# A change to a kernel

A Trainium2 kernel in raw Bass. Each change is traced through the code before it is run; then its result is given, and at the end why.

## The inputs

From the reference program:

~~~python
D_MODEL = 1024
BATCH = 1
SEQ = 512
DEPTH = 1
DEC_BATCH = 8
DEC_SEQ = 1
PAST_LEN = 1024
PAGE_SIZE = 128
HEAD_DIM = 64
POOL_WINDOWS = (2, 4, 8, 16)
POOL_WIDTH = D_MODEL // 4
POOL_GROUP = POOL_WIDTH // len(POOL_WINDOWS)
POOL_STATE = max(POOL_WINDOWS) - 1
NSA_WIDTH = D_MODEL // 2
NSA_HEADS = NSA_WIDTH // HEAD_DIM
NSA_KV_HEADS = 2
NSA_REP = NSA_HEADS // NSA_KV_HEADS
N_BRANCH = 3
CMP_BLOCK = 32
CMP_STRIDE = 16
CMP_HIDDEN = 2 * HEAD_DIM
SEL_BLOCK = 64
SEL_TOPK = 16
CMP_PER_SEL = SEL_BLOCK // CMP_STRIDE
WINDOW = 512
FORCE_BONUS = 1000.0
MEM_LEN = 256
MEM_WIDTH = D_MODEL - POOL_WIDTH - NSA_WIDTH
MEM_HEADS = 4
MEM_HEAD_DIM = MEM_WIDTH // MEM_HEADS
ROPE_DIM = HEAD_DIM // 4
ROPE_THETA = 500000.0
N_EXPERT_GROUPS = 4
EXPERTS_PER_GROUP = 8
TOP_K_INNER = 2
EXPERT_FF = 512
Q_BLOCK = 128
N_KV_SLOTS = 4
NSA_KV_WIDTH = N_BRANCH * 2 * NSA_KV_HEADS * HEAD_DIM
GATE_WIDTH = NSA_HEADS * N_BRANCH
EPS = 1e-6
~~~

The reference program's inputs, by name, type and shape:

~~~text
x_prompt: float32 [1, 512, 1024]
x_sample: float32 [8, 1, 1024]
cache_kv: float32 [1, 80, 128, 4, 2, 64]
cache_win: float32 [1, 8, 512, 2, 2, 64]
state_pool: float32 [1, 8, 15, 256]
cache_mem_kv: float32 [1, 8, 256, 2, 4, 64]
page_table: int32 [8, 8]
mem_prompt: float32 [1, 256, 1024]
g_attn: float32 [1, 1024]
w_in: float32 [1, 1024, 1816]
g_q: float32 [1, 64]
g_k: float32 [1, 3, 64]
pe_cmp: float32 [1, 2, 32, 64]
w_cmp1: float32 [1, 2, 2048, 128]
w_cmp2: float32 [1, 2, 128, 64]
w_pool: float32 [1, 4, 64, 64]
s_pool: float32 [1, 256]
g_mem: float32 [1, 1024]
w_mem_kv: float32 [1, 1024, 512]
g_mq: float32 [1, 64]
g_mk: float32 [1, 64]
g_mix: float32 [1, 1024]
w_out: float32 [1, 1024, 1024]
g_ffn: float32 [1, 1024]
w_router1: float32 [1, 1024, 4]
b_router1: float32 [1, 4]
w_router2: float32 [1, 1024, 4, 8]
b_router2: float32 [1, 4, 8]
w_gate: float32 [1, 4, 8, 1024, 512]
w_up: float32 [1, 4, 8, 1024, 512]
w_down: float32 [1, 4, 8, 512, 1024]
~~~

## The kernel

This version passes the check below. Parts that the changes do not touch are left out, as marked.

~~~python
from contextlib import ExitStack
import concourse.bass as bass
from concourse import mybir
F32 = mybir.dt.float32
BF16 = mybir.dt.bfloat16
I32 = mybir.dt.int32
U32 = mybir.dt.uint32
ALU = mybir.AluOpType
ACT = mybir.ActivationFunctionType
AX = mybir.AxisListType
P = 128
D = 1024
KD = D // P
T = 512
NB = 8
PAST = 1024
PAGE = 128
HD = 64
R, G = 4, 2
H = R * G
MEM = 256
MH = 4
EPS = 1e-6
SCALE = HD ** -0.5
# ... lines 25 to 27 left out
TILES = T // P
ROWS = [P] * TILES + [NB]
# ... lines 30 to 35 stand in the diff
U0, Q0, K0, M0, V0, G0 = 0, 256, 768, 1152, 1408, 1792
# ... lines 37 to 42 stand in the diff
CAP = 64
NTOK = T + NB
# ... lines 45 to 95 left out
        before = ((tout + P - tin < win) & (tout + P - tin > 0)) / np.float32(win)
# ... lines 97 to 130 left out
class Kernel:
    def __init__(self, nc, ins, outs):
        self.nc, self.ins, self.outs = nc, ins, outs
        self.stack = ExitStack()
        self.n_sems, self.stage_sems = 0, []
    def sb(self, name, shape, dt=F32, stack=None):
        return (stack or self.stack).enter_context(self.nc.sbuf_tensor(name, shape, dt))
    def sem(self, name, stack):
        self.n_sems += 1
        s = self.nc.alloc_semaphore(f"{name}_{self.n_sems}")
        if stack is not self.stack:
            self.stage_sems.append(s)
        return s
    def close(self, stage):
        stage.close()
        self.nc.clear_and_free_semaphores(self.stage_sems)
        self.nc.all_engine_barrier()
# ... lines 148 to 153 stand in the diff
        first, sample = 2, 2 + TILES
# ... lines 155 to 171 stand in the diff
        x_in = [S(f"x_in{j}") for j in range(3)]
        dve_step = S("dve_step")
        xn_ready, xT_in_psum, xT_ready, z_in_psum, z_ready = (S(n) for n in (
            "xn_ready", "xT_in_psum", "xT_ready", "z_in_psum", "z_ready"))
        ms_ready, rms_ready, sq_ready, gms_ready, grms_ready, z_done, stored = (S(n) for n in (
# ... lines 177 to 182 stand in the diff
            return memz[:, t, :] if t < first else z[:, t - first, :]
# ... lines 184 to 197 stand in the diff
            sp.dma_start(w_mem[:, :, :], I["w_mem"].rearrange("(p k) n -> p k n", k=KD)).then_inc(wmem_in, 16)
            sp.dma_start(xin[1][0:rows[1], :], xs[1]).then_inc(x_in[1], 16)
            for j in range(4):
                sp.dma_start(early[:, 2 * j:2 * j + 2, :] if j < 3 else late[:, :, :], I["w_in"].rearrange("(p k) n -> p k n", k=KD)[:, 2 * j:2 * j + 2, :]).then_inc(win_in, 16)
                if j == 0:
                    sp.dma_start(g_head[:, :], I["g_head"].partition_broadcast(P)).then_inc(head_in, 16)
                    sp.dma_start(xin[2][0:rows[2], :], xs[2]).then_inc(x_in[2], 16)
            for t in range(3, n_items):
                sp.wait_ge(xn_ready, t - 2)
# ... lines 207 to 222 left out
            for t in range(5):
                r = ROWS[t]
                sp.wait_ge(z_done, first + t + 1)
                if t < TILES:
                    kv, win, at = O["kv_p"], O["win_p"], t * P
                else:
                    kv, win, at = O["kv_s"], None, 0
                dst = kv[at:at + r, :].rearrange("p (b s c) -> p b s c", b=2, s=2)
                sp.dma_start(dst[:, :, 0, :], k3(t, r)[:, 0:2, :]).then_inc(stored, 16)
                sp.dma_start(dst[:, :, 1, :], v3(t, r)[:, 0:2, :]).then_inc(stored, 16)
                if t < TILES:
                    sp.dma_start(win[at:at + r, 0:128], k3(t, r)[:, 2, :]).then_inc(stored, 16)
                    sp.dma_start(win[at:at + r, 128:256], v3(t, r)[:, 2, :]).then_inc(stored, 16)
                else:
                    dst = O["win_s"].rearrange("(b n) c -> b n c", b=NB)[:, T - 1, :]
                    sp.dma_start(dst[:, 0:128], k3(t, r)[:, 2, :]).then_inc(stored, 16)
                    sp.dma_start(dst[:, 128:256], v3(t, r)[:, 2, :]).then_inc(stored, 16)
# ... lines 240 to 248 stand in the diff
            w = (T - 1) * 256
            pool.dma_start(dst[:, 0:w].rearrange("b (a n) -> b a n", a=7), src[:, 256:256 + w].rearrange("b (a n) -> b a n", a=7)).then_inc(self.moved, 16)
# ... lines 251 to 258 stand in the diff
                dve.wait_ge(x_in[t % 3], 16 * (t // 3 + 1))
                if t >= 2:
                    dve.wait_ge(xT_in_psum, t - 1)
                ch.then(nc.vector.tensor_tensor_reduce(xn[0:r, t % 2, :], xin[t % 3][0:r, :], xin[t % 3][0:r, :], 1.0, 0.0,
                                                       ALU.mult, ALU.add, stat[0:r, t, 0:1]))
                nc.vector.tensor_scalar(stat[0:r, t, 1:2], stat[0:r, t, 0:1], 1.0 / D, EPS, ALU.mult, ALU.add).then_inc(ms_ready, 1)
# ... lines 265 to 270 left out
            def heads(t):
                r = rows[t]
                at, n = groups(t)
# ... lines 274 to 300 left out
                nc.vector.tensor_tensor(x2, rot[:, 2, :, :], rot[:, 3, :, :], ALU.add).then_inc(z_done, 1)
            norm(0)
            norm(1)
            for t in range(n_items):
# ... lines 305 to 312 stand in the diff
            def roots(t):
                n = groups(t)[1]
                act.wait_ge(gms_ready, t + 1)
                nc.scalar.activation(gstat[0:rows[t], t, 0:n], gstat[0:rows[t], t, 0:n], ACT.Sqrt).then_inc(grms_ready, 1)
            def take_x(t):
                act.wait_ge(xT_in_psum, t + 1)
                if t >= 2:
                    act.wait_ge(z_in_psum, done(t - 1))
                nc.scalar.copy(xT[:, t % 2, :, 0:rows[t]], pt[:, :, 0:rows[t]]).then_inc(xT_ready, 1)
# ... lines 322 to 324 left out
            for t in range(n_items):
# ... lines 326 to 330 left out
                for a in range(chunks[t]):
                    act.wait_ge(z_in_psum, done(t) + a + 1)
                    dst = memz[:, t, :] if t < first else z[0:r, t - first, a * ZC:(a + 1) * ZC]
                    nc.scalar.copy(dst, in_psum(t, a)).then_inc(z_ready, 1)
                act.wait_ge(z_ready, done(t + 1))
                at, n = groups(t)
                if t >= 2:
# ... lines 338 to 345 stand in the diff
                if t >= 1:
                    pe.wait_ge(xT_ready, t)
                for k in range(KD):
                    ins = nc.tensor.transpose(pt[:, k, 0:r], xn[0:r, t % 2, k:D:KD], self.c(C_ID, r, r))
                ins.then_inc(xT_in_psum, 1)
            def bank_free(t, a):
                if t == first and a < 2:
                    pe.wait_ge(z_ready, a + 1)
                if t > first:
                    pe.wait_ge(z_ready, done(t - 1) + a + 1)
# ... lines 356 to 363 left out
            for t in range(n_items):
# ... lines 365 to 377 left out
                else:
                    for a in range(chunks[t]):
# ... lines 380 to 386 stand in the diff
        if s == NB:
            for c in range(2):
                sp.dma_start(dst[:, c, :, 0:256], self.outs["kv_p"][256 * c:256 * c + 256, 0:256].rearrange("(p t) c -> p t c", t=2)).then_inc(self.kv_in[i % 4], 16)
            return
        src = self.ins["cache_kv"].rearrange("(g p t) c -> g p (t c)", p=64, t=2)
        for pg in range(4):
            at = sp.value_load(self.pages[0:1, bass.ds(s * NB + 4 * hf + pg, 1)], min_val=0, max_val=src.shape[0] - 1)
            half = slice(64 * (pg % 2), 64 * (pg % 2) + 64)
            sp.dma_start(dst[half, pg // 2, :, :].rearrange("p t c -> p (t c)"),
                         src[bass.ds(at, 1), :, :].rearrange("g p c -> (g p) c")).then_inc(self.kv_in[i % 4], 16)
    def half_in(self, eng, i):
        eng.wait_ge(self.kv_in[i % 4], sum(32 if HALVES[j][0] == NB else 64 for j in range(i % 4, i + 1, 4)))
    def stream(self):
        nc, I, O = self.nc, self.ins, self.outs
        st = ExitStack()
# ... lines 402 to 427 stand in the diff
        small_in_psum, q_ready, turned, out_a, out_d, sorted_ = (S(n) for n in (
            "small_in_psum", "q_ready", "turned", "out_a", "out_d", "sorted"))
        hid_in_psum, hx_ready, he_ready, gel_ready, kc_in_psum, vc_in_psum, kc_ready, vc_ready = (S(n) for n in (
            "hid_in_psum", "hx_ready", "he_ready", "gel_ready", "kc_in_psum", "vc_in_psum", "kc_ready", "vc_ready"))
        gate_out, gate_in, gclamp, gexp, gsig = (S(n) for n in ("gate_out", "gate_in", "gclamp", "gexp", "gsig"))
        scored, cs_in_psum, ec, pc, imp_in_psum, es, ps_ready, pT_in_psum, pT_ready, o_in_psum, oT_ready, os_in_psum = (S(n) for n in (
            "scored", "cs_in_psum", "ec", "pc", "imp_in_psum", "es", "ps_ready", "pT_in_psum", "pT_ready", "o_in_psum", "oT_ready", "os_in_psum"))
        ps, z = self.ps, self.z
# ... lines 436 to 442 left out
        slot_of = {s: j % 3 for j, s in enumerate(ORDER)}
# ... lines 444 to 451 left out
        late = self.w_a[:, 2048:6144]
        Vm = [self.w_a[:, at:at + 2048].rearrange("p (b j d) -> p b j d", b=4, j=2) for at in (6144, 0)]
        ssb, swb, smb = late[0:64, 0:1040], late[0:64, 1040:1568], late[0:32, 2400:2656]
        pTw = late[:, 1568:1824].rearrange("p (a b) -> p a b", a=4)
        pTm = late[:, 1824:1888].rearrange("p (a b) -> p a b", a=2)
        pTs = late[:, 1888:2400].rearrange("p (a b) -> p a b", a=8)
        dgn = late[0:64, 2656:2784].rearrange("p (a b) -> p a b", a=2)
        nw = late[0:NB, 2784:2912].rearrange("p (a b) -> p a b", a=2)
# ... lines 460 to 479 stand in the diff
                        src = ps[:, 5, :]
                    nc.vector.tensor_copy(dst, src).then_inc(out_d, 1)
            def gelu(j, q):
                dve.wait_ge(hid_in_psum, 2 * j + q + 1)
# ... lines 484 to 490 stand in the diff
                nc.vector.tensor_tensor(t, t, x, ALU.mult).then_inc(hx_ready, 1)
                dve.wait_ge(he_ready, 2 * j + q + 1)
                nc.vector.scalar_tensor_tensor(x, t, 1.0, x, ALU.add, ALU.mult).then_inc(gel_ready, 1)
            def keep_k(j):
                dve.wait_ge(kc_in_psum, j + 1)
                nc.vector.tensor_copy(kcT[:, 3 * j:3 * j + 3, 0:NC_S], ps[:, 6, 0:3 * NC_S].rearrange("p (s n) -> p s n", s=3)).then_inc(kc_ready, 1)
# ... lines 497 to 508 stand in the diff
                nc.vector.tensor_copy(Q[half, :].rearrange("p (b x) -> p b x", x=72)[:, :, g:g + 2 * R:2],
                                      cmp_[half, 0:32].rearrange("p (r b) -> p b r", r=R))
                for hp in range(2):
                    h = 2 * hp + g
# ... lines 513 to 519 stand in the diff
            def peak(j, rows, src, mark):
                ch.then(nc.vector.tensor_reduce(sst[0:rows, j, 0:1], src, AX.X, ALU.max))
                ch.then(nc.vector.tensor_scalar(sst[0:rows, j, 1:2], sst[0:rows, j, 0:1], -SCALE, None, ALU.mult))
                marks[mark] = ch.n
            def weights(j, rows, probs, gate, mark):
                ch.then(nc.vector.reciprocal(sst[0:rows, j, 3:4], sst[0:rows, j, 2:3]))
# ... lines 526 to 590 left out
            nc.vector.tensor_copy(late[:, 1888:2400], ps[:, 4, :])
# ... lines 592 to 594 left out
            nc.vector.tensor_copy(om, ps[:, 0, :]).then_inc(oT_ready, 1)
# ... lines 596 to 606 stand in the diff
            for b in range(NB):
                sp.dma_start(Vw[:, b, :, :], srcw[b, :, :, 128:256]).then_inc(v_in, 16)
            for u in range(2):
# ... lines 610 to 619 stand in the diff
            nc.gpsimd.memset(imp[:, :, :], 0.0).then_inc(zeroed, 1)
            def sort(i):
                s, hf = HALVES[i]
                self.half_in(pool, i)
# ... lines 624 to 641 stand in the diff
            for i in range(3, 6):
                sort(i)
            pool.wait_ge(gate_out, 16)
            with nc.allow_non_contiguous_dma("192 gates"):
                for b in range(NB):
                    pool.dma_start(g64[H * b:H * b + H, :], self.gate_dram[b].rearrange("(q c) -> c q", q=3)).then_inc(gate_in, 16)
            for i in range(6, len(HALVES)):
# ... lines 649 to 656 stand in the diff
                act.dma_start(winK[:, b % 2, :, :], srcw[b, :, :, 0:128]).then_inc(wk_in[b % 2], 16)
# ... lines 658 to 670 stand in the diff
                    nc.scalar.copy(dst, src).then_inc(out_a, 1)
                if s + 2 < NB:
                    act.wait_ge(turned, first[s] + 8)
                    load(s + 2)
# ... lines 675 to 681 stand in the diff
                tanh(j, 0)
# ... lines 683 to 688 left out
            nc.scalar.activation(smb[:, :], smb[:, :], ACT.Exp, bias=sst[0:32, 1, 1:2], scale=SCALE,
                                 accum_out=sst[0:32, 1, 2:3]).then_inc(es, 1)
            act.wait_ge(steps_d, marks["wmax"])
            nc.scalar.activation(swb[:, 1:513], swb[:, 1:513], ACT.Exp, bias=sst[:, 2, 1:2], scale=SCALE,
                                 accum_out=sst[:, 2, 2:3]).then_inc(es, 1)
            tanh(2, 1)
            act.wait_ge(steps_d, marks["cmax"])
            nc.scalar.activation(scb[:, 0:NC_S], scb[:, 0:NC_S], ACT.Exp, bias=sst[:, 0, 1:2], scale=SCALE,
                                 accum_out=sst[:, 0, 2:3]).then_inc(es, 1)
# ... lines 698 to 709 stand in the diff
                    pe.wait_ge(out_d if n % 2 else out_a, n // 2)
                dst = ps[:, 4 + n % 2, :]
# ... lines 712 to 730 left out
            def small():
                for r in range(R):
                    nc.tensor.transpose(cmp_[:, 8 * r:8 * r + 8], z[0:NB, smp, Q0 + 128 * r:Q0 + 128 * r + 128], ident(NB))
                for j in range(2):
                    nc.tensor.transpose(cmp_[:, 32 + 8 * j:40 + 8 * j], z[0:NB, smp, M0 + 128 * j:M0 + 128 * j + 128], ident(NB))
                for j in range(2):
                    ins = nc.tensor.transpose(cmp_[:, 48 + 8 * j:56 + 8 * j], z[0:NB, smp, K0 + 128 * (j + 1):K0 + 128 * (j + 2)], ident(NB))
                ins.then_inc(small_in_psum, 1)
            def compress(j, q, taps):
                if taps[0] == 0:
                    last = ORDER[3 * j + 2]
                    upto = first[last] + min(4, units[last])
                    pe.wait_ge(out_a, upto // 2)
# ... lines 744 to 756 stand in the diff
            def score(s, part):
                q = Q[:, 64 * s:64 * s + 64]
# ... lines 759 to 767 left out
                elif part == 2:
                    for a in range(2):
                        nc.tensor.matmul(misc[64:96, 128:384], Qm[:, a, 32 * s:32 * s + 32], KmT[:, a, :], **add)
                else:
                    for a in range(2):
                        ins = nc.tensor.matmul(misc[0:64, 64 + a:65 + a], q, kTn[:, a, s:s + 1], **add)
# ... lines 774 to 789 stand in the diff
                    turn(s, u)
                    if before is not None:
                        score(before, u)
                if s == NB:
                    score(before, 2)
# ... lines 795 to 800 stand in the diff
                if j in (4, 7):
# ... lines 802 to 827 left out
            at = lambda b, n: slice(32 * (b % 4), 32 * (b % 4) + n)
# ... lines 829 to 857 left out
            for n, (src, bank, wide) in enumerate(((oa, 4, 128), (om, 5, 256))):
                for c in range(H if n == 0 else MH):
                    for u in range(2):
# ... lines 861 to 866 stand in the diff
        w, RG = self.w_b, 2 * D + 256 + 36
# ... lines 868 to 875 left out
        I, consts_in, wout_in, x_in = self.ins, self.mix_consts_in, self.wout_in, self.x4_in
# ... lines 877 to 886 left out
    def attend(self):
        nc, I, O = self.nc, self.ins, self.outs
        st = ExitStack()
        S = lambda n: self.sem(n, st)
        ps, z, o = self.ps, self.z, self.o
# ... lines 892 to 900 left out
        zb = self.sb("zb2", [1, 512], BF16, stack=st)
        mz_in, gclamp, gexp, steps, zeroed, turned, out_a, out_d = (S(n) for n in (
# ... lines 903 to 919 left out
        block = st.enter_context(nc.Block("attend"))
        @block.sync
        def _(sp):
            for j in range(2):
                sp.dma_start(mz[:, j, :], O["mem_p"][j * P:(j + 1) * P, :]).then_inc(mz_in, 16)
            self.load_mix(sp)
        @block.gpsimd
        def _(pool):
            nc.gpsimd.memset(zb[:, :], 0.0).then_inc(zeroed, 1)
        @block.tensor
        def _(pe):
# ... lines 931 to 982 left out
            def value(u):
# ... lines 984 to 992 left out
                for j in range(2):
# ... lines 994 to 1003 left out
                    else:
                        v = V0 + 128 * (1 if kind == "sel" else 2) + 64 * j
                        for i, r in enumerate(rs):
                            c = 2 * r + j
                            for k in range(t + 1):
                                at = 128 * ((t + 1) * i + k)
# ... lines 1010 to 1030 left out
        def _(dve):
# ... lines 1032 to 1109 left out
        def _(act):
# ... lines 1111 to 1115 left out
            def exp(u):
# ... lines 1117 to 1125 left out
                else:
                    n = shape(u)[0]
                    for i in range(2 * n):
                        ins = nc.scalar.activation(pr[:, i // n, i % n, :], sc[:, i // n, i % n, :], ACT.Exp, bias=stt[:, u % 2, 1, i:i + 1],
                                                   scale=SCALE, accum_out=stt[:, u % 2, 2, i:i + 1])
# ... lines 1131 to 1149 left out
    def mix(self):
        nc, I, O = self.nc, self.ins, self.outs
        st = ExitStack()
        S = lambda n: self.sem(n, st)
        ps, z, o = self.ps, self.z, self.o
# ... lines 1155 to 1163 left out
        junk = self.sb("junk4", [P, 512], stack=st)
# ... lines 1165 to 1175 left out
        stored = [S(f"h_stored{j}") for j in range(2)]
# ... lines 1177 to 1185 left out
        block = st.enter_context(nc.Block("mix"))
        @block.sync
        def _(sp):
            for u in range(3):
                self.load_unit(sp, u)
            sp.wait_ge(u_kept, 2)
            for u in range(6, 8):
                self.load_unit(sp, u)
            for t in range(NT):
                r = ROWS[t]
                if t == NT - 1:
                    sp.wait_ge(h_in_psum, TILES + 4)
                    for u in range(3, 5):
                        self.load_unit(sp, u)
                sp.wait_ge(hn_ready, t + 1)
                sp.dma_start(self.hn_dram[t * P:t * P + r, :], hn[0:r, t % 2, :]).then_inc(stored[t % 2], 16)
                sp.dma_start(O["y"][t * P:t * P + r, :], h[0:r, t % 2, :]).then_inc(stored[t % 2], 16)
                if t + 2 < NT:
                    sp.wait_ge(stored[t % 2], 32 * (t // 2 + 1))
                    sp.dma_start(xin[0:ROWS[t + 2], t % 2, :], I["x"][(t + 2) * P:(t + 2) * P + ROWS[t + 2], :]).then_inc(x_in[t % 2], 16)
            sp.wait_ge(stored[0], 32 * ((NT + 1) // 2))
            sp.wait_ge(stored[1], 32 * (NT // 2))
            sp.wait_ge(l_out, NT)
            self.load_unit(sp, 5)
        @block.gpsimd
        def _(pool):
            nc.gpsimd.tensor_copy(zu[:, 0:TILES, :], z[:, 0:TILES, U0:U0 + 256]).then_inc(u_kept, 1)
            nc.gpsimd.tensor_copy(zu[0:NB, TILES, :], z[0:NB, TILES, U0:U0 + 256]).then_inc(u_kept, 1)
            nc.gpsimd.memset(one[:, :, :, :], 0.0).then_inc(cleared, 1)
            nc.gpsimd.memset(cnt[:, :, :], 0.0).then_inc(cleared, 1)
            nc.gpsimd.memset(lg[:, :, :], 0.0).then_inc(cleared, 1)
            pool.wait_ge(table_ready, 1)
            pool.wait_ge(stored[0], 32 * ((NT + 1) // 2))
            pool.wait_ge(stored[1], 32 * (NT // 2))
            pool.wait_ge(l_in_psum, NT)
            for p in range(2):
                self.gather(pool, p)
        @block.tensor
        def _(pe):
# ... lines 1225 to 1332 left out
        def _(act):
# ... lines 1334 to 1366 left out
        def _(dve):
# ... lines 1368 to 1387 left out
            def norm_mix(t):
# ... lines 1389 to 1394 left out
                parts = ((zu[0:r, t, :], 0, 256), (ot[0:r, 0:512], 256, 512), (ot[0:r, 512:768], 768, 256))
# ... lines 1396 to 1554 left out
    def experts(self):
        nc, I, O = self.nc, self.ins, self.outs
        st = ExitStack()
        S = lambda n: self.sem(n, st)
        ps, xg, xg_in, unit_in = self.ps, self.xg, self.xg_in, self.unit_in
# ... lines 1560 to 1562 left out
        xT = self.sb("xTe", [P, 2, KD, 2 * CAP], stack=st)
# ... lines 1564 to 1582 left out
        block = st.enter_context(nc.Block("experts"))
        @block.sync
        def _(sp):
            for u in range(8, NU):
                if u >= RING:
                    n, m = (u - RING) // 3, (u - RING) % 3
                    if m == 0:
                        sp.wait_ge(gate_done, 2 * n + 2)
                    elif m == 1:
                        sp.wait_ge(up_done, 2 * n + 2)
                    else:
                        sp.wait_ge(y_in_psum, 2 * n + 2)
                self.load_unit(sp, u)
            with needed(sp):
                sp.wait_ge(y_in_psum, 2 * NEXP)
                vg, vu = (I[w].rearrange("(e p k) f -> e p k f", p=P, k=KD) for w in ("w_gate", "w_up"))
                vd = I["w_down"].rearrange("(e h p j) d -> e p h j d", h=2, p=P, j=KF // 2)
                with sp.Fori(0, NOVER) as j:
                    sp.wait_ge(tile_free, j + 1)
                    e = sp.value_load(self.over_e[0:1, bass.ds(j, 1)], min_val=0, max_val=NEXP - 1)
                    for u, v in enumerate((vg, vu)):
                        sp.dma_start(self.gate_or_up(u), v[bass.ds(e, 1), :, :, :].rearrange("e p k f -> (e p) k f")).then_inc(o_w_in, 16)
                    sp.dma_start(self.down_half(2), vd[bass.ds(e, 1), :, :, :, :].rearrange("e p h j d -> (e p) h j d")).then_inc(o_w_in, 16)
        @block.gpsimd
        def _(pool):
            pool.wait_ge(x_turned, 2)
            self.gather(pool, 2)
            for n in range(NEXP):
                if n % 2 == 0 and n // 2 + 3 < NEXP // 2:
                    pool.wait_ge(x_turned, n + 4)
                    self.gather(pool, n // 2 + 3)
                pool.wait_ge(y_copied, n + 1)
                if n >= 1:
                    pool.wait_ge(y_out, 16 * n)
                scatter(pool, n, n % 2, y_out)
            pool.wait_ge(self.moved, 32)
            pool.wait_ge(y_out, 16 * NEXP)
            with needed(pool):
                pool.wait_ge(x_turned, NEXP)
                pool.wait_ge(y_copied, NEXP)
                pool.sem_inc(tile_free, 1)
                for j in range(NOVER):
                    n = NEXP + j
                    pool.indirect_dma_start(out=xg[0:CAP, 0, :], out_offset=None, in_=self.hn_dram,
                                            in_offset=bass.IndirectOffsetOnAxis(ap=self.over_rows[:, j:j + 1].bitcast(U32), axis=0),
                                            bounds_check=NTOK - 1, oob_is_err=False).then_inc(o_xg_in, 16)
                    pool.wait_ge(o_y_ready, j + 1)
                    scatter(pool, n, 0, o_y_out)
                    pool.wait_ge(o_y_out, 16 * (j + 1))
                    pool.sem_inc(tile_free, 1)
        @block.tensor
        def _(pe):
            def turn(out, rows, chunks):
                m, w = rows.shape
                ident = self.consts[0:m, C_ID:C_ID + m]
                for k in range(chunks):
                    dst, src = ps[:, out, m * k:m * k + m], rows[:, k:w:chunks]
# ... lines 1640 to 1717 left out
        def _(dve):
# ... lines 1719 to 1752 left out
        def _(act):
            def tanh(n):
                act.wait_ge(gate_done, n * 2 + 2)
                if n >= 2:
                    act.wait_ge(hh_ready, n - 1)
                nc.scalar.activation(gc[:, n % 2, :], ps[0:2 * CAP, n % 2, 0:FH], ACT.Tanh, scale=0.5).then_inc(ge_ready, 1)
            def take_y(n):
                act.wait_ge(y_in_psum, n * 2 + 2)
                if n >= 2:
                    act.wait_ge(y_out, 16 * (n - 1))
                nc.scalar.activation(yb[:, n % 2, :], ps[0:2 * CAP, 6 + n % 2, :], ACT.Copy, scale=self.slot_w[:, n:n + 1]).then_inc(y_copied, 1)
            tanh(0)
            for n in range(1, NEXP):
                tanh(n)
                take_y(n - 1)
            take_y(NEXP - 1)
            with needed(act):
                act.wait_ge(y_out, 16 * NEXP)
                with act.Fori(0, NOVER) as j:
                    act.wait_ge(o_gate_up, j + 1)
                    nc.scalar.activation(gc[:, 0, :], ps[:, 0, 0:FH], ACT.Tanh, scale=0.5).then_inc(o_ge, 1)
                    act.wait_ge(o_y_psum, j + 1)
                    nc.scalar.activation(yb[:, 0, :], ps[:, 6, :], ACT.Copy, scale=self.slot_w[:, bass.ds(j + NEXP, 1)]).then_inc(o_y_ready, 1)
        self.close(st)
    def run(self):
        nc = self.nc
        sb = self.sb
        with self.stack:
            self.moved = self.sem("moved", self.stack)
            self.pages = sb("pages", [1, NB * NB], I32)
            self.pe_pos = sb("pe_pos", [P, 2, 16])
# ... lines 1784 to 1791 left out
            self.ps = self.stack.enter_context(nc.psum_tensor("ps", [P, 8, 512], F32))
# ... lines 1793 to 1801 left out
            self.xg = sb("xg", [P, 2, D])
            self.over_e = sb("over_e", [1, NOVER], I32)
            self.n_over = sb("n_over", [1, 1], I32)
            self.z = sb("z", [P, TILES + 1, ZW])
# ... lines 1806 to 1818 stand in the diff
                    self.mix()
            self.experts()
def kernel(**inputs):
# ... lines 1822 to 1834 left out
    arrays = {
# ... lines 1836 to 1841 left out
        "g_head": np.concatenate([np.tile(f["g_q"][0], H), np.repeat(f["g_k"][0][:, None], G, 1).reshape(-1),
# ... lines 1843 to 1863 left out
    ins = {k: nc.dram_tensor(f"in_{k}", v.shape, mybir.dt.from_np(v.dtype), kind="ExternalInput").ap() for k, v in arrays.items()}
# ... lines 1865 to 1873 left out
~~~

## The check

Each version is built for the chip and then run in the instruction-level simulator with its race detector on. The run must end, and the outputs must be finite and agree with the reference within bounds. A version can fail by a data race, a semaphore race, a deadlock, NaN or inf, wrong values, a read of memory that it has not written, or a refusal by the build. The simulator fills memory that was never written with NaN and refuses most reads of bytes that still belong to an earlier tile.

## Change 1, to the kernel above

~~~diff
--- before.py
+++ after.py
@@ -30,6 +30,7 @@
 NC_P = T // 16 - 1
 NC_S = PAST // 16 - 1
 NSEQ = NB + 1
+N_ITEMS = 2 + TILES + 1
 ORDER = [0, 1, NB] + list(range(2, NB))
 HALVES = [(s, hf) for s in ORDER for hf in range(2 if s < NB else 1)]
 KP = ORDER.index(NB)
@@ -37,6 +38,7 @@
 ZW = 1816
 ZC = ZW // 4
 NG = (V0 - Q0) // HD
+FRONT = 2 * ZW + 2 * KD * P + 3 * (V0 - Q0) + HD * MH + 4 * N_ITEMS + 4 * D
 NEXP = 32
 FF = 512
 KF = FF // P
@@ -148,6 +150,12 @@
         self.stage_sems = []
     def c(self, at, n, rows=P):
         return self.consts[0:rows, at:at + n]
+    def front_parts(self, sizes):
+        parts, at = [], 0
+        for n in sizes:
+            parts.append(self.front[:, at:at + n])
+            at += n
+        return parts
     def project(self):
         nc, I, O = self.nc, self.ins, self.outs
         st = ExitStack()
@@ -155,17 +163,16 @@
         n_items = sample + 1
         rows = [P, P] + ROWS
         early = self.w_b[:, 0:6 * ZW].rearrange("p (k n) -> p k n", n=ZW)
-        late = self.sb("w_in", [P, KD - 6, ZW], stack=st)
+        late, xT, junk, g_head, stat, xn, g_rows = self.front_parts(
+            (2 * ZW, 2 * KD * P, 2 * (V0 - Q0), V0 - Q0 + HD * MH, n_items * 4, 2 * D, 2 * D))
+        late = late.rearrange("p (k n) -> p k n", n=ZW)
+        xT = xT.rearrange("p (j k n) -> p j k n", j=2, k=KD)
+        junk, xn, g_rows = (a.rearrange("p (j n) -> p j n", j=2) for a in (junk, xn, g_rows))
+        stat = stat.rearrange("p (t n) -> p t n", n=4)
         w_in = [early[:, k, :] for k in range(6)] + [late[:, k, :] for k in range(KD - 6)]
         w_mem = self.raw[:, 2:4, :, :, :].rearrange("p s a b c -> p (s a b) c")
-        g_rows = self.sb("g_rows", [P, 2, D], stack=st)
-        g_head = self.sb("g_head", [P, V0 - Q0 + HD * MH], stack=st)
         xin2 = self.xg
         xin = [xin2[:, 0, :], xin2[:, 1, :], self.w_b[:, 6 * ZW:6 * ZW + D]]
-        xn = self.sb("xn", [P, 2, D], stack=st)
-        xT = self.sb("xT", [P, 2, KD, P], stack=st)
-        junk = self.sb("junk", [P, 2, V0 - Q0], stack=st)
-        stat = self.sb("stat", [P, n_items, 4], stack=st)
         gstat = self.w_b[:, 6 * ZW + D:6 * ZW + D + n_items * NG].rearrange("p (t n) -> p t n", n=NG)
         S = lambda n: self.sem(n, st)
         consts_in, gains_in, head_in, win_in, wmem_in = S("consts_in"), S("gains_in"), S("head_in"), S("win_in"), S("wmem_in")
@@ -177,6 +184,7 @@
             "ms_ready", "rms_ready", "sq_ready", "gms_ready", "grms_ready", "z_done", "stored"))
         pz, pt = self.pz, self.pt
         z = self.z
+        self.norm_done, self.turned_x, self.z_made, self.z_kept, self.heads_done, self.stored = xn_ready, xT_in_psum, z_in_psum, z_ready, z_done, stored
         memz = self.raw[:, 0, 0, :, :]
         xs = [I["mem"][j * P:(j + 1) * P, :] for j in range(2)] + [I["x"][t * P:t * P + ROWS[t], :] for t in range(5)]
         def zt(t):
@@ -184,14 +192,13 @@
         def groups(t):
             return (0, MH) if t < first else (Q0, NG)
         chunks = [1, 1] + [4] * (TILES + 1)
+        self.z_chunks = sum(chunks)
         done = lambda t: sum(chunks[:t])
         def in_psum(t, a):
             if t < first:
                 return pz[:, t, :]
             return pz[:, a, 0:ZC] if t < sample else pz[32 * a:32 * a + NB, a, 0:ZC]
-        block = st.enter_context(nc.Block("project"))
-        @block.sync
-        def _(sp):
+        def sync(sp):
             sp.dma_start(xin[0][0:rows[0], :], xs[0]).then_inc(x_in[0], 16)
             sp.dma_start(self.consts[:, :], I["consts"]).then_inc(consts_in, 16)
             sp.dma_start(g_rows[:, :, :], I["g_rows"].partition_broadcast(P)).then_inc(gains_in, 16)
@@ -240,9 +247,7 @@
                     sp.dma_start(O["pool_s"].rearrange("(b n) c -> b n c", b=NB)[:, STATE - 1, :],
                                  z[0:NB, t, U0:U0 + 256]).then_inc(stored, 16)
             sp.dma_start(O["pool_p"], z[P - STATE:P, TILES - 1, U0:U0 + 256]).then_inc(stored, 16)
-            sp.wait_ge(stored, 16 * (2 + 4 * TILES + 5 + 1))
-        @block.gpsimd
-        def _(pool):
+        def gpsimd(pool):
             pool.wait_ge(win_in, 64)
             src = I["cache_win"].rearrange("(b n) c -> b (n c)", b=NB)
             dst = O["win_s"].rearrange("(b n) c -> b (n c)", b=NB)
@@ -251,8 +256,7 @@
             src = I["state_pool"].rearrange("(b n) c -> b (n c)", b=NB)
             dst = O["pool_s"].rearrange("(b n) c -> b (n c)", b=NB)
             pool.dma_start(dst[:, 0:(STATE - 1) * 256], src[:, 256:STATE * 256]).then_inc(self.moved, 16)
-        @block.vector
-        def _(dve):
+        def vector(dve):
             ch = Chain(dve, dve_step)
             def norm(t):
                 r = rows[t]
@@ -305,8 +309,7 @@
                 if t + 2 < n_items:
                     norm(t + 2)
                 heads(t)
-        @block.scalar
-        def _(act):
+        def scalar(act):
             def root(t):
                 act.wait_ge(ms_ready, t + 1)
                 nc.scalar.activation(stat[0:rows[t], t, 2:3], stat[0:rows[t], t, 1:2], ACT.Sqrt).then_inc(rms_ready, 1)
@@ -338,8 +341,7 @@
                     act.wait_ge(z_done, t - 1)
                 nc.scalar.activation(junk[0:r, t % 2, 0:n * HD], zt(t)[0:r, at:at + n * HD], ACT.Square).then_inc(sq_ready, 1)
                 roots(t)
-        @block.tensor
-        def _(pe):
+        def tensor(pe):
             def turn(t):
                 r = rows[t]
                 pe.wait_ge(xn_ready, t + 1)
@@ -380,7 +382,8 @@
                         bank_free(t, a)
                         for k in range(KD):
                             product(t, a, k)
-        self.close(st)
+        st.close()
+        return sync, gpsimd, vector, scalar, tensor
     def load_half(self, sp, i):
         s, hf = HALVES[i]
         dst = self.raw[:, i % 4, :, :, :]
@@ -402,26 +405,23 @@
         S = lambda n: self.sem(n, st)
         raw, w1 = self.raw, self.w1
         kvc = self.xg.rearrange("p u (c a t d) -> p u c a t d", c=2, a=4, t=2)
-        winK = self.sb("winK", [P, 2, 4, 128], stack=st)
-        memK = self.sb("memK", [P, 2, 2, 256], stack=st)
-        XT = self.sb("XT", [P, 2, 3, G, 8, 64], stack=st)
-        KsT = self.sb("KsT", [P, 1024], stack=st)
-        KwT = self.sb("KwT", [P, 512], stack=st)
-        KmT = self.sb("KmT", [P, 2, 256], stack=st)
-        w2 = self.sb("w2", [P, 2, 64], stack=st)
-        w2pad = self.sb("w2pad", [P, G, 128], stack=st)
-        hbias = self.sb("hbias", [P, 2], stack=st)
         NG3 = 3 * G * NC_S
-        gx = self.sb("gx", [P, 2, NG3], stack=st)
-        gt = self.sb("gt", [P, 2, NG3], stack=st)
+        xk, KsT, KwT, KmT, gxk, _, xv, gxv, _, Q, Qm, w2, w2pad, imp, scb, sst, kTn, gat, g64, hbias, zb, _, winK, memK = self.front_parts(
+            (3072, 1024, 512, 512, NG3, 182, 3072, NG3, 290, NB * 72, 2 * NB * 36, 128, 256, 96, 64, 16, 16, 24, 3, 2, 256, 35, 1024, 1024))
+        XT = [a.rearrange("p (s g r m) -> p s g r m", s=3, g=G, r=8) for a in (xk, xv)]
+        gx = [gxk, gxv]
+        gt = self.os_buf[:, 0:2 * NG3].rearrange("p (q n) -> p q n", q=2)
+        KmT = KmT.rearrange("p (a n) -> p a n", a=2)
+        winK = winK.rearrange("p (u j c) -> p u j c", u=2, j=4)
+        memK = memK.rearrange("p (u j c) -> p u j c", u=2, j=2)
+        Qm = Qm.rearrange("p (a n) -> p a n", a=2)
+        w2, w2pad, kTn = (a.rearrange("p (q n) -> p q n", q=2) for a in (w2, w2pad, kTn))
+        scb, gat, g64 = scb[0:64, :], gat[0:NB, :], g64[0:64, :]
+        sst = sst[0:64, :].rearrange("p (a b) -> p a b", a=4)
+        imp = imp[0:64, :].rearrange("p (a b) -> p a b", a=6)
+        zb = zb[0:1, :].bitcast(BF16)
         Vs = self.w_b[:, 0:8192].rearrange("p (b c t d) -> p b c t d", b=NB, c=4, t=2)
         Vw = self.w_b[:, 8192:12288].rearrange("p (b c d) -> p b c d", b=NB, c=4)
-        Q = self.sb("Q", [P, NB * 72], stack=st)
-        Qm = self.sb("Qm", [P, 2, NB * 36], stack=st)
-        kTn = self.sb("kTn", [P, 2, NB], stack=st)
-        zb = XT[0:1, 0, 0, 0, :, :].rearrange("p r m -> p (r m)")[:, 0:256].bitcast(BF16)
-        gat = self.sb("gat", [NB, 24], stack=st)
-        g64 = self.sb("g64", [64, 3], stack=st)
         wk_in, mk_in = ([S(f"{n}_in{j}") for j in range(2)] for n in ("wk", "mk"))
         v_in, w_in_, zeroed, steps_d, vs_ready, xt_cleared, pe_ready = (S(n) for n in (
             "v_in", "cmp_w_in", "zeroed", "stream_dve", "vs_ready", "xt_cleared", "pe_ready"))
@@ -460,20 +460,14 @@
         oa, om = late[:, 2912:3168], late[:, 3168:3680]
         pTc = late[0:64, 3680:3744]
         zb2 = late[0:1, 3744:4000].bitcast(BF16)
-        scb = self.sb("scb", [64, 64], stack=st)
-        sst = self.sb("sst", [64, 4, 4], stack=st)
-        imp = self.sb("imp", [64, 6, 16], stack=st)
-        block = st.enter_context(nc.Block("stream"))
         marks = {}
-        @block.vector
-        def _(dve):
+        def vector(dve):
             ch = Chain(dve, steps_d)
-            dve.wait_ge(zeroed, 6)
             def out(s):
                 for u in range(1, units[s], 2):
                     dve.wait_ge(turned, first[s] + u + 1)
                     if u < 4:
-                        dst = XT[:, u % 2, slot_of[s], :, :, 32 * (u // 2):32 * (u // 2) + 32]
+                        dst = XT[u % 2][:, slot_of[s], :, :, 32 * (u // 2):32 * (u // 2) + 32]
                         src = ps[:, 5, :].rearrange("p (g m r) -> p g r m", g=G, r=8)
                     else:
                         dst = KsT[:, 512:1024] if u == 5 else KmT[:, :, :].rearrange("p a n -> p (a n)")
@@ -484,7 +478,7 @@
                 if j == 0:
                     at = (2 * G) * NC_S + NC_P + 1
                     ch.then(nc.vector.tensor_copy(hbias[:, q:q + 1], ps[:, 6 + q, at:at + 1]))
-                x, t = gx[:, q, :], gt[:, q, :]
+                x, t = gx[q], gt[:, q, :]
                 ch.then(nc.vector.tensor_scalar(x, ps[:, 6 + q, 0:NG3], hbias[:, q:q + 1], None, ALU.add))
                 ch.then(nc.vector.tensor_tensor(t, x, x, ALU.mult))
                 ch.then(nc.vector.tensor_scalar(t, t, 0.044715, 1.0, ALU.mult, ALU.add))
@@ -497,12 +491,14 @@
             def keep_v(j):
                 dve.wait_ge(vc_in_psum, j + 1)
                 nc.vector.tensor_copy(vc[0:NC_S, 3 * j:3 * j + 3, :], ps[0:NC_S, 7, 0:384].rearrange("p (s n) -> p s n", s=3)).then_inc(vc_ready, 1)
+            out(0)
+            dve.wait_ge(zeroed, 6)
             nc.vector.tensor_scalar(gat[:, :], z[0:NB, smp, G0:G0 + 24], -80.0, None, ALU.max).then_inc(gclamp, 1)
-            dve.wait_ge(small_in_psum, 1)
             dve.wait_ge(w_in_, 16)
             nc.vector.tensor_scalar(w2pad[:, 0, 0:64], w2[:, 0, :], 0.5, None, ALU.mult)
             nc.vector.tensor_scalar(w2pad[:, 1, 64:128], w2[:, 0, :], 0.5, None, ALU.mult)
             nc.vector.tensor_scalar(w2[:, 1, :], w2[:, 1, :], 0.5, None, ALU.mult)
+            dve.wait_ge(small_in_psum, 1)
             nc.vector.tensor_copy(kTn[:, :, :], cmp_[:, 48:64].rearrange("p (a b) -> p a b", a=2))
             for g in range(G):
                 half = slice(64 * g, 64 * g + 64)
@@ -513,7 +509,6 @@
                     ins = nc.vector.tensor_copy(Qm[half, hp, :].rearrange("p (b x) -> p b x", x=36)[:, :, h:h + 1],
                                                 cmp_[half, 32 + 8 * hp:40 + 8 * hp].unsqueeze(2))
             ins.then_inc(q_ready, 1)
-            out(0)
             dve.wait_ge(gexp, 1)
             ch.then(nc.vector.tensor_scalar(gat[:, :], gat[:, :], 1.0, None, ALU.add))
             nc.vector.reciprocal(gat[:, :], gat[:, :]).then_inc(gsig, 1)
@@ -596,11 +591,13 @@
             dve.wait_ge(os_in_psum, 1)
             nc.vector.tensor_copy(self.o_s[:, 0:512], ps[0:NB, 4, :])
             nc.vector.tensor_copy(self.o_s[:, 512:768], ps[0:NB, 5, 0:256])
-        @block.sync
-        def _(sp):
+        def sync(sp):
+            sp.wait_ge(self.turned_x, N_ITEMS)
             sp.dma_start(w2[:, :, :], I["w_cmp2"].rearrange("q p n -> p q n")).then_inc(w_in_, 16)
             for i in range(4, len(HALVES)):
                 half_free(sp, i - 4)
+                if HALVES[i][0] == NB:
+                    sp.wait_ge(self.stored, 16 * (2 + 4 * TILES + 5 + 1))
                 self.load_half(sp, i)
             srcw = I["cache_win"].rearrange("(b p j) c -> b p j c", b=NB, j=4)
             srcm = I["cache_mem"].rearrange("(b p j) c -> b p j c", b=NB, j=2)
@@ -610,10 +607,10 @@
                 half_free(sp, len(HALVES) - 2 + u)
                 for b in range(4):
                     sp.dma_start(Vm[u][:, b, :, :], srcm[4 * u + b, :, :, 256:512]).then_inc(v_in, 16)
-        @block.gpsimd
-        def _(pool):
+        def gpsimd(pool):
+            pool.wait_ge(self.turned_x, N_ITEMS)
             nc.gpsimd.memset(zb, 0.0).then_inc(zeroed, 1)
-            nc.gpsimd.memset(Q[:, :], 0.0).then_inc(zeroed, 1)
+            nc.gpsimd.memset(Q, 0.0).then_inc(zeroed, 1)
             nc.gpsimd.memset(Qm[:, :, :], 0.0).then_inc(zeroed, 1)
             nc.gpsimd.memset(w2pad[:, :, :], 0.0).then_inc(zeroed, 1)
             nc.gpsimd.memset(scb[:, :], 0.0).then_inc(zeroed, 1)
@@ -624,18 +621,25 @@
                 if i >= 2:
                     r, h = HALVES[i - 2]
                     pool.wait_ge(turned, first[r] + 2 * h + 2)
+                else:
+                    pool.wait_ge(self.norm_done, N_ITEMS)
                 for c in range(2):
                     ins = nc.gpsimd.tensor_copy(kvc[:, i % 2, c, :, :, :], raw[:, i % 4, c, :, 0:256].rearrange("p t (a d) -> p a t d", a=4))
                 ins.then_inc(sorted_, 1)
                 if s < NB:
+                    if i == 0:
+                        pool.wait_ge(self.z_made, self.z_chunks)
                     nc.gpsimd.tensor_copy(Vs[:, s, 2 * hf:2 * hf + 2, :, :].rearrange("p c t d -> p (c t) d"),
                                           raw[:, i % 4, :, :, 384:512].rearrange("p c t d -> p (c t) d")).then_inc(vs_ready, 1)
             sort(0)
             sort(1)
-            nc.gpsimd.memset(XT[:, :, 2, :, :, 32:64].rearrange("p q g r m -> p q (g r) m"), 0.0).then_inc(xt_cleared, 1)
-            pool.wait_ge(xt_cleared, 1)
+            pool.wait_ge(self.heads_done, N_ITEMS)
+            for q in range(2):
+                nc.gpsimd.memset(XT[q][:, 2, :, :, 32:64], 0.0).then_inc(xt_cleared, 1)
+            pool.wait_ge(xt_cleared, 2)
             pool.wait_ge(self.w1_in, 32)
-            nc.gpsimd.tensor_copy(XT[:, :, 2, 0, :, 32:34], self.pe_pos[:, :, :].rearrange("p q (a r) -> p q r a", r=8)).then_inc(pe_ready, 1)
+            for q in range(2):
+                nc.gpsimd.tensor_copy(XT[q][:, 2, 0, :, 32:34], self.pe_pos[:, q, :].rearrange("p (a r) -> p r a", r=8)).then_inc(pe_ready, 1)
             sort(2)
             pool.wait_ge(gsig, 1)
             pool.dma_start(self.gate_dram, gat[:, :]).then_inc(gate_out, 16)
@@ -649,8 +653,7 @@
                 sort(i)
             pool.wait_ge(turned, NUNIT)
             nc.gpsimd.memset(zb2, 0.0).then_inc(zeroed, 1)
-        @block.scalar
-        def _(act):
+        def scalar(act):
             srcw = I["cache_win"].rearrange("(b p j) c -> b p j c", b=NB, j=4)
             srcm = I["cache_mem"].rearrange("(b p j) c -> b p j c", b=NB, j=2)
             def load(b):
@@ -658,13 +661,11 @@
                 act.dma_start(memK[:, b % 2, :, :], srcm[b, :, :, 0:256]).then_inc(mk_in[b % 2], 16)
             load(0)
             load(1)
-            act.wait_ge(gclamp, 1)
-            nc.scalar.activation(gat[:, :], gat[:, :], ACT.Exp, scale=-1.0).then_inc(gexp, 1)
             def out(s):
                 for u in range(0, units[s], 2):
                     act.wait_ge(turned, first[s] + u + 1)
                     if u < 4:
-                        dst = XT[:, u % 2, slot_of[s], :, :, 32 * (u // 2):32 * (u // 2) + 32]
+                        dst = XT[u % 2][:, slot_of[s], :, :, 32 * (u // 2):32 * (u // 2) + 32]
                         src = ps[:, 4, :].rearrange("p (g m r) -> p g r m", g=G, r=8)
                     else:
                         dst, src = KsT[:, 0:512] if u == 4 else KwT[:, :], ps[:, 4, :]
@@ -675,7 +676,10 @@
             def tanh(j, q):
                 act.wait_ge(hx_ready, 2 * j + q + 1)
                 nc.scalar.activation(gt[:, q, :], gt[:, q, :], ACT.Tanh, scale=0.7978845608028654).then_inc(he_ready, 1)
-            for s in ORDER[0:3]:
+            out(0)
+            act.wait_ge(gclamp, 1)
+            nc.scalar.activation(gat[:, :], gat[:, :], ACT.Exp, scale=-1.0).then_inc(gexp, 1)
+            for s in ORDER[1:3]:
                 out(s)
             for j in range(2):
                 a, b, c = ORDER[3 * j + 3:3 * j + 6]
@@ -698,12 +702,8 @@
             act.wait_ge(steps_d, marks["smax"])
             nc.scalar.activation(ssb[:, 0:1025], ssb[:, 0:1025], ACT.Exp, bias=sst[:, 3, 1:2], scale=SCALE,
                                  accum_out=sst[:, 3, 2:3]).then_inc(es, 1)
-        @block.tensor
-        def _(pe):
+        def tensor(pe):
             ident = lambda n, at=0: self.consts[at:at + n, C_ID + at:C_ID + at + n]
-            pe.wait_ge(zeroed, 6)
-            for a in range(4):
-                nc.tensor.matmul(ps[:, a, :], zb[0:1, 0:128], zb[0:1, :], start=True, stop=False, skip_group_check=True)
             def turn(s, u):
                 n = first[s] + u
                 if n >= 2:
@@ -744,13 +744,13 @@
                     pe.wait_ge(out_d, upto // 2)
                     if j == 0:
                         pe.wait_ge(self.w1_in, 32)
-                        pe.wait_ge(pe_ready, 1)
+                        pe.wait_ge(pe_ready, 2)
                         pe.wait_ge(q_ready, 1)
                     else:
                         pe.wait_ge(kc_ready if q == 0 else vc_ready, j)
                 for l in taps:
                     ins = nc.tensor.matmul(ps[:, 6 + q, 0:NG3], w1[:, q, l, :],
-                                           XT[:, q, :, :, l % 8, l // 8:l // 8 + NC_S].rearrange("p s g m -> p (s g) m"), start=(l == 0), stop=(l == 15))
+                                           XT[q][:, :, :, l % 8, l // 8:l // 8 + NC_S].rearrange("p s g m -> p (s g) m"), start=(l == 0), stop=(l == 15))
                 if l == 15:
                     ins.then_inc(hid_in_psum, 1)
             add = dict(start=False, stop=False, skip_group_check=True)
@@ -774,16 +774,15 @@
                     ins.then_inc(scored, 1)
             def blocks_k(j):
                 pe.wait_ge(gel_ready, 2 * j + 1)
-                gk = gx[:, 0, :].rearrange("p (s g n) -> p g s n", s=3, g=G)
+                gk = gx[0].rearrange("p (s g n) -> p g s n", s=3, g=G)
                 for g in range(G):
                     ins = nc.tensor.matmul(ps[:, 6, 0:3 * NC_S], w2pad[:, g, :], gk[:, g, :, :], start=(g == 0), stop=(g == 1))
                 ins.then_inc(kc_in_psum, 1)
             def blocks_v(j):
                 pe.wait_ge(gel_ready, 2 * j + 2)
                 for c in range(3 * G):
-                    ins = nc.tensor.matmul(ps[0:NC_S, 7, 64 * c:64 * c + 64], gx[:, 1, NC_S * c:NC_S * c + NC_S], w2[:, 1, :], start=True, stop=True)
+                    ins = nc.tensor.matmul(ps[0:NC_S, 7, 64 * c:64 * c + 64], gx[1][:, NC_S * c:NC_S * c + NC_S], w2[:, 1, :], start=True, stop=True)
                 ins.then_inc(vc_in_psum, 1)
-            small()
             for j, s in enumerate(ORDER):
                 before = None if j == 0 or ORDER[j - 1] == NB else ORDER[j - 1]
                 for u in range(min(4, units[s])):
@@ -795,6 +794,13 @@
                     score(before, 3)
                 for u in range(4, units[s]):
                     turn(s, u)
+                if j == 0:
+                    pe.wait_ge(zeroed, 6)
+                    pe.wait_ge(self.z_kept, self.z_chunks)
+                    for a in range(4):
+                        nc.tensor.matmul(ps[:, a, :], zb[0:1, 0:128], zb[0:1, :], start=True, stop=False, skip_group_check=True)
+                    pe.wait_ge(self.heads_done, N_ITEMS)
+                    small()
                 if j in (2, 5):
                     compress(j // 3, 0, range(16))
                     compress(j // 3, 1, range(16))
@@ -861,6 +867,31 @@
                         v = src[:, wide * u + (64 * (c % 2) if n == 0 else 64 * c):][:, 0:64]
                         ins = nc.tensor.matmul(ps[0:NB, bank, 64 * c:64 * c + 64], self.c(C_SEL + NB * (8 * u + c), NB), v, start=(u == 0), stop=(u == 1))
             ins.then_inc(os_in_psum, 1)
+        st.close()
+        return sync, gpsimd, vector, scalar, tensor
+    def project_and_stream(self, st):
+        project, stream = self.project(), self.stream()
+        block = st.enter_context(self.nc.Block("project_and_stream"))
+        @block.vector
+        def _(dve):
+            project[2](dve)
+            stream[2](dve)
+        @block.sync
+        def _(sp):
+            project[0](sp)
+            stream[0](sp)
+        @block.gpsimd
+        def _(pool):
+            project[1](pool)
+            stream[1](pool)
+        @block.scalar
+        def _(act):
+            project[3](act)
+            stream[3](act)
+        @block.tensor
+        def _(pe):
+            project[4](pe)
+            stream[4](pe)
         self.close(st)
     def alloc_mix(self, stack):
         sb = lambda *a: self.sb(*a, stack=stack)
@@ -1806,13 +1837,15 @@
             flat = self.z[:, :, :].rearrange("p t c -> p (t c)")
             self.units = [w[:, UNIT * j:UNIT * j + UNIT] for w in (self.w_a, self.w_b) for j in range(3)] + [flat[:, UNIT * j:UNIT * j + UNIT] for j in range(2)]
             with ExitStack() as front:
-                self.o_s = sb("o_s", [NB, 768], stack=front)
+                self.os_buf = sb("os_buf", [P, 768], stack=front)
+                self.o_s = self.os_buf[0:NB, :]
                 with ExitStack() as blocks:
                     self.kcv = sb("kcv", [P, NSEQ * 192], stack=blocks)
                     self.kcT = self.kcv[:, 0:NSEQ * 64].rearrange("p (s n) -> p s n", s=NSEQ)
                     self.vc = self.kcv[0:64, NSEQ * 64:].rearrange("p (s n) -> p s n", s=NSEQ)
-                    self.project()
-                    self.stream()
+                    with ExitStack() as st:
+                        self.front = sb("front", [P, FRONT], stack=st)
+                        self.project_and_stream(st)
                     self.o = sb("o", [P, TILES, 768], stack=blocks)
                     self.alloc_mix(blocks)
                     self.attend()
~~~

### Trace

1. The diff, hunk by hunk.
 - Constants: `N_ITEMS` and `FRONT`. `front_parts` slices one SBUF buffer.
 - Project: its seven private tensors become slices of `front`; semaphores are published on `self`; the final `stored` wait goes; bodies become returned functions.
 - Stream: its tensors become slices of `front`; `gt` moves into `os_buf`; `XT` and `gx` become lists.
 - Vector: `out(0)` moves ahead of the `zeroed` wait, the gates and the `Q` copies.
 - Sync: waits on `turned_x`, and on `stored` before the `NB` half.
 - GpSimd: waits on `turned_x`, `norm_done`, `z_made`, `heads_done`; two clears and two `pe_pos` copies.
 - Scalar: `out(0)` moves ahead of the gate exponential.
 - Tensor: zeroing of banks 0 to 3 and `small()` move behind the eight turns of the first sequence.
 - One Block runs both halves per engine; `run` allocates `front`.

2. Layout. `N_ITEMS` = 2+4+1 = 7. `FRONT` = 3632+2048+3456+256+28+4096 = 13516.
 Project: late [0,3632), xT [3632,5680), junk [5680,7984), g_head [7984,9392), stat [9392,9420), xn [9420,11468), g_rows [11468,13516).
 Stream, with `NG3` = 378: xk [0,3072), KsT to 4096, KwT to 4608, KmT to 5120, gxk to 5498, gap to 5680, xv to 8752, gxv to 9130, gap to 9420, Q to 9996, Qm to 10572, w2 to 10700, w2pad to 10956, imp to 11052, scb to 11116, sst, kTn, gat, g64, hbias to 11177, zb to 11433, gap to 11468, winK to 12492, memK to 13516.
 Both lists end at 13516. Project's old tensors had that same total, so space does not grow. `gt` needs 756 of the 768 columns of `os_buf`.

3. Who may write over `xn`? GpSimd's memsets and the `w2` load each follow `wait_ge(self.turned_x, N_ITEMS)`. `ins.then_inc(xT_in_psum, 1)` sits on the last transpose of an item, so value 7 means that all reads of `xn` are over. Vector reaches `gat` only after `zeroed` 6, and six memsets bring it there: zb, Q, Qm, w2pad, scb, imp. Closed.

4. Who may write over `g_rows`? Scalar issues `load(0)` and `load(1)` at once. In project it has passed `take_x(6)`, which waits for `xT_in_psum` 7, itself behind `xn_ready` 7, after the last norm. The gains are no longer read.

5. Late weights under xk: Scalar's `out(0)` writes `XT[0]` only after `turned` 1. That transpose is issued after every project matmul, and the Trainium skill's TensorE page says matmuls complete in program order. GpSimd's clear of slot 2, [2048,3072), follows `wait_ge(self.z_made, self.z_chunks)` inside `sort(0)`; 1+1+5·4 = 22 is also the last count Scalar waits for, `done(6)+3+1`. xT under KsT, KwT, KmT and gxk is covered by the same order.

6. junk and g_head under xv: Vector writes `XT[1]` after its own `heads(6)`, behind Scalar's Square. GpSimd's slot 2 of xv is [7728,8752), after `heads_done` 7. The two clears give `xt_cleared` 2, and two copies give `pe_ready` 2, matching both waits. Source `pe_pos[:, q, :]` becomes [P,8,2], as does the destination. No fault.

7. `kvc` is `xg`, the old input buffer. Sorts 0 and 1 wait for `norm_done` 7; later ones wait for turns of the half two back. `Vs`, columns 0 to 8191 of `w_b`, follows `z_made` 22. `Vw`, 8192 to 12287, covers weights, `xin[2]` and `gstat`. Sync issues it after i = 4, the `NB` half, whose wait is 16·(2+16+5+1) = 384. Those stores follow `z_done` 7, so the last readers are done. The same wait orders the read of `kv_p` from DRAM and replaces the removed project wait.

8. PSUM: zeroing banks 0 to 3 waits for `z_kept` 22, Scalar's last copy out of `pz`. Turns 0 and 1 write banks 4 and 5 with no new wait. The allocation of `pt` is left out, but Scalar's copy from it gives `xT_ready`, which the last item's products need before they read `xT`. Bank reuse is then ordered even if `pt` lies there.

9. Deadlock? Turn n = 2 needs `out_a` 1 and n = 3 needs `out_d` 1. Both `out(0)` calls come first on their engines, and neither depends on `small_in_psum` or the gates. After eight turns TensorE waits for `zeroed` 6 and `heads_done` 7, runs `small()`, Vector makes `Q`, Scalar makes `gexp`, and GpSimd passes `gsig` after `sort(2)`. Half 3 is sorted next, in time for `turn(1,2)`. The last sequences use the unchanged pattern. No cycle appears.

10. Does moving `out(0)` lose an order on `Q`? Formerly `ins.then_inc(q_ready, 1)` preceded `out(0)`, so any wait on `out_d` 1 implied `Q`, `Qm` and `kTn`. Now `out_d` reaches 4 before those copies. With j = 1, `turn(1,0)` is n = 8 and waits for `out_a` 4, then `score(0, 0)` reads `Q`. The printed `q_ready` wait is in `compress`, first reached at j = 2. By `turn(1,3)`, n = 11, `out_d` 5 does imply `Q`, but parts 0 to 2 of the scoring are earlier. The opening branches of `score` are left out and may hold a `q_ready` wait; the printed lines neither close this nor show the fault.

11. `gt` and `o_s` share bytes. Vector writes `o_s` at the very end, after `os_in_psum`. `gt` is last read by Vector's final gelu behind `he_ready`, and Scalar's last tanh is before that.

12. Lifetimes: project semaphores stay in `stage_sems` until the joint `close(st)`, so none is cleared under a stream wait. `front` closes inside that `close(st)`, after the Block. `zb` begins at column 11177, four-byte aligned, which suits its bf16 view.

13. Forecast: the overlays close by named waits. The riskiest access is the first `score(0, 0)` read of `Q`, where a data race is the fault to expect if the left-out head of `score` lacks `q_ready`. Among visible overlays the riskiest is GpSimd's clear of xk over late weights, closed by `z_made` 22. No printed line proves a failure, so a pass is the likelier result.

Verdict before the run: it passes the check (chance of passing: 64 in 100).

### Result

The version failed with a data race.

~~~text
RaceCondition: Single-core race (core 0)
WRITE(front) without proper synchronization with prior op READ(front) which is DVE instruction #99, but this WRITE is only synchronized with DVE instructions through #98.
Prior Instruction I-223 : DVE TensorTensor wait:S[dve_step_38]>=45 out=[dt.float32@z_set+7520:[[9080, 8], [64, 14], [1, 8]]] in=[dt.float32@front_set+5680:[[13516, 8], [1, 112]], dt.float32@front_set+5792:[[13516, 8], [1, 112]]] op=AluOpType.subtract 
Current Instruction I-226 : DVE TensorCopy wait:S[turned_64]>=2 out=[dt.float32@front_set+5680:[[13516, 128], [64, 16], [1, 32]]] in=[dt.float32@ps_set+2560:[[4096, 128], [256, 2], [1, 8], [8, 32]]]  update:S[out_d_66]++1
~~~

## Trying a fix

The message names two Vector instructions. I-226 is the first copy of stream's `out(0)`: it waits for `turned` 2 and writes `XT[1]` at `front` column 5680. The read it overtakes, I-223, is #99, the subtract near the end of project's `heads`, which reads `junk` at 5680 and 5792. `junk` starts at 3632+2048 = 5680 and `xv` at 3072+1024+512+512+378+182 = 5680. Step 6 trusted program order on Vector, which is not completion; the known count stops at #98. The change set this off by giving `xv` those columns. A repair must wait for `z_done` 7, raised by the add that follows the subtract, before `out(0)`; that covers every later Vector write there too. Step 10's doubt on `Q` is a like slip: likely the left-out head of `score` has no wait. TensorE should therefore take `q_ready` right after `small()`.

~~~diff
--- before.py
+++ after.py
@@ -492,4 +492,5 @@
                 dve.wait_ge(vc_in_psum, j + 1)
                 nc.vector.tensor_copy(vc[0:NC_S, 3 * j:3 * j + 3, :], ps[0:NC_S, 7, 0:384].rearrange("p (s n) -> p s n", s=3)).then_inc(vc_ready, 1)
+            dve.wait_ge(self.heads_done, N_ITEMS)
             out(0)
             dve.wait_ge(zeroed, 6)
@@ -802,4 +803,5 @@
                     pe.wait_ge(self.heads_done, N_ITEMS)
                     small()
+                    pe.wait_ge(q_ready, 1)
                 if j in (2, 5):
                     compress(j // 3, 0, range(16))
~~~

`heads_done` 7 comes from the final rotation add, behind the reported subtract, so both reads of `junk` are finished before `XT[1]` is written. Vector raises that count itself beforehand, so the wait cannot block. `q_ready` needs `out(0)`, the six clears, `w2` and `small()`, all available once TensorE has issued `small()`, so no cycle forms. No space or count changes. The remaining risk is another overlay race among left-out lines that this one hid. Chance of passing: 77 in 100.

The patched version passed the check.

The run confirms that the `z_done` wait cures the reported race in the simulator; the patched version was not run on a chip. The second hunk was tested by no run alone and rests on a guess at the left-out head of `score`, so it may be more order than needed.

## Why change 1 failed

The checker gave no credit for program order on Vector's queue: a Vector write over bytes that an earlier Vector instruction read needs an explicit drain, or a wait that orders it after that read is complete, directly or through another engine's count. The missing credit shows in the message, where the write, with its wait on `turned` 2, is still ordered with Vector only through #98. Before the change `XT` was a separate tensor, and `self.close` with its all-engine barrier stood between the halves. Harm on a chip is unclear: the Trainium skill's VectorE page reports stale same-engine reads after writes, the opposite order.

The trace in hindsight. Step 6 went wrong: "Vector writes `XT[1]` after its own `heads(6)`". It took issue order for completion. That the rotary scratch `rot` lies in `junk` rests on the message, since its definition is left out, but the printed code was enough to ask for a wait: `heads` ends with an add that raises `z_done`, no printed Vector line waits on it, and `Chain` with `dve_step` shows that the kernel orders even neighbouring Vector instructions by semaphore. Step 2 had the collision in its own numbers: junk [5680,7984) and xv from 5680. Step 6 checked GpSimd's clear for `heads_done` 7, yet did not ask the same of Vector. Step 13's claim that the overlays close by named waits is therefore false, and so is its choice of GpSimd's clear of xk as the riskiest visible overlay.

Step 10's suspicion about `score(0, 0)` and `Q` is not the reported fault. Nor is it a like slip, as the try calls it: it concerns a TensorE read of what Vector writes, not two instructions of one engine. The patched version adds a `q_ready` wait there, so its pass cannot tell whether the order was missing. The layout sums in step 2 recount correctly.

To carry over. When a change overlays two phases' buffers and removes the barrier between them, look for a completion wait or an explicit drain on every reuse, including reuse by the same engine: for this checker, a Vector write over bytes that Vector read earlier needs a wait or an explicit drain that orders it after that read.
